# A change to a kernel

A Trainium2 kernel in raw Bass. Each change is traced through the code before it is run; then its result is given, and at the end why.

## The inputs

From the reference program:

~~~python
D_MODEL = 2048
BATCH = 1
SEQ = 256
DEPTH = 1
DEC_BATCH = 8
DEC_SEQ = 4
PAST_LEN = 2048
PAGE_SIZE = 128
HEAD_DIM = 64
A_WINDOW = 128
A_Q_HEADS = 16
A_KV_HEADS = 2
A_GROUP = A_Q_HEADS // A_KV_HEADS
B_PATTERNS = ((128, 1), (512, 4), (2048, 16))
B_N_GROUPS = 3
B_HEADS = 8
N_HEADS_TOTAL = A_Q_HEADS + B_N_GROUPS * B_HEADS
NUM_BUCKETS = 32
REL_MAX_DIST = 2048
BLOCK = 128
D_FF = -(-8 * D_MODEL // (3 * 256)) * 256
ALPHA = (2 * DEPTH) ** 0.25
BETA = (8 * DEPTH) ** -0.25
SCALE = HEAD_DIM ** -0.5
LN_EPS = 1e-5
A_OUT_W = A_Q_HEADS * HEAD_DIM
A_KV_W = A_KV_HEADS * HEAD_DIM
B_QKV_W = B_N_GROUPS * B_HEADS * HEAD_DIM
B_OUT_W = B_HEADS * HEAD_DIM
SPLIT_POINTS = (A_OUT_W, A_OUT_W + A_KV_W, A_OUT_W + 2 * A_KV_W, A_OUT_W + 2 * A_KV_W + B_QKV_W, A_OUT_W + 2 * A_KV_W + 2 * B_QKV_W, A_OUT_W + 2 * A_KV_W + 3 * B_QKV_W, A_OUT_W + 2 * A_KV_W + 3 * B_QKV_W + D_MODEL)
IN_W = A_OUT_W + 2 * A_KV_W + 3 * B_QKV_W + 2 * D_MODEL
def setup_inputs(seed: int = 0) -> dict:
    key = jax.random.key(seed)
    ks = jax.random.split(key, 20)
    def nrm(k, shape, scale=1.0):
        return jax.random.normal(k, shape, jnp.float32) * scale
    return {
        'x_prompt': nrm(ks[0], (BATCH, SEQ, D_MODEL)),
        'x_sample': nrm(ks[1], (DEC_BATCH, DEC_SEQ, D_MODEL)),
        'cache_a': nrm(ks[2], (DEPTH, DEC_BATCH, min(A_WINDOW, PAST_LEN), 2, A_KV_HEADS, HEAD_DIM)),
        'cache_b1': nrm(ks[3], (DEPTH, DEC_BATCH, min(B_PATTERNS[0][0], PAST_LEN), 2, B_HEADS, HEAD_DIM)),
        'cache_b2': nrm(ks[4], (DEPTH, DEC_BATCH, min(B_PATTERNS[1][0], PAST_LEN), 2, B_HEADS, HEAD_DIM)),
        'cache_b3': nrm(ks[5], (DEPTH, DEC_BATCH, min(B_PATTERNS[2][0], PAST_LEN), 2, B_HEADS, HEAD_DIM)),
        'rel_bias': nrm(ks[6], (NUM_BUCKETS, N_HEADS_TOTAL), 0.5),
        'w_in': nrm(ks[7], (DEPTH, D_MODEL, IN_W), D_MODEL ** -0.5),
        'a_sink': nrm(ks[8], (DEPTH, A_Q_HEADS), 0.5),
        'w_oa': nrm(ks[9], (DEPTH, A_OUT_W, D_MODEL), A_OUT_W ** -0.5),
        'w_ob': nrm(ks[10], (DEPTH, B_OUT_W, D_MODEL), B_OUT_W ** -0.5),
        'w_out': nrm(ks[11], (DEPTH, D_MODEL, D_MODEL), BETA * D_MODEL ** -0.5),
        'ln1_g': 1.0 + nrm(ks[12], (DEPTH, D_MODEL), 0.05),
        'ln1_b': nrm(ks[13], (DEPTH, D_MODEL), 0.02),
        'w_ffn_in': nrm(ks[14], (DEPTH, D_MODEL, 2 * D_FF), D_MODEL ** -0.5),
        'w_ffn_out': nrm(ks[15], (DEPTH, D_FF, D_MODEL), BETA * D_FF ** -0.5),
        'ln2_g': 1.0 + nrm(ks[16], (DEPTH, D_MODEL), 0.05),
        'ln2_b': nrm(ks[17], (DEPTH, D_MODEL), 0.02),
    }
def setup_inputs(seed=0):
    import zlib
    import numpy as np
    out = dict(_drawn_inputs(seed))
    spreads = {}
    factors = {'a_sink': 26.102, 'ln1_b': 2.672, 'ln2_b': 2.83}
    for name, (base, spread) in spreads.items():
        noise = np.random.default_rng([zlib.crc32(name.encode()), seed]).standard_normal(out[name].shape)
        drawn = base * np.exp(spread * noise) if base else spread * noise
        out[name] = jnp.asarray(drawn.astype(out[name].dtype))
    for name, factor in factors.items():
        out[name] = (out[name] * factor).astype(out[name].dtype)
    return out
~~~

## The kernel

This version passes the check below. Parts that the changes do not touch are left out, as marked.

~~~python
import math
from contextlib import ExitStack
import numpy as np
import concourse.bass as bass
from concourse import mybir
F32 = mybir.dt.float32
F32R = mybir.dt.float32r
ALU = mybir.AluOpType
ACT = mybir.ActivationFunctionType
AX = mybir.AxisListType.X
P = 128
D = 2048
SEQ = 256
DB, DS = 8, 4
NS = DB * DS
T = SEQ + NS
KT = D // P
DH = 64
QH, KVH = 16, 2
BH, BG = 8, 3
# ... lines 21 to 24 left out
NH = QH + BG * BH
BUCKETS = 32
# ... lines 27 to 30 left out
LOW = -3.0e38
# ... lines 32 to 36 left out
NKEY_B = 3 * P + 3 * NS
NKEY_A = P + NS
# ... lines 39 to 43 left out
def constants():
# ... lines 45 to 68 left out
    for r in range(P):
        b4, t = r // 32, r % DS
        for bb in range(2):
# ... lines 72 to 77 left out
            for k in range(NS):
                kb, kt = k // DS, k % DS
# ... lines 80 to 89 left out
    def __init__(self, chunk0, tile0, set0, groups, chunks, tiles=4, sets=1):
        self.chunk0, self.tile0, self.set0, self.groups, self.chunks = chunk0, tile0, set0, groups, chunks
        self.tiles, self.sets = tiles, sets
    def after(self, groups, chunks, tiles=4, sets=1):
# ... lines 94 to 113 left out
UNITS = [[(h, "a", h, 0)] for h in range(QH)] + \
        [[(QH + BG * h + g, "b", h, g) for g in range(BG)] for h in range(BH)]
TABLE_ROWS = [h for h in range(QH)] + [QH + BH * g + h for h in range(BH) for g in range(BG)]
def build(nc, x_prompt, x_sample, cache_a, cache_b1, cache_b2, cache_b3, rel_bias, w_in, a_sink, w_oa,
# ... lines 118 to 125 left out
    with ExitStack() as ctx:
        base = (nc.sbuf_base + 63) // 64 * 64
        def at(name, shape, offset, dt=F32):
            return nc.alloc_sbuf_tensor_at(name, shape, dt, offset=base + offset)
# ... lines 130 to 136 left out
        xs_p = at("xs_p", [P, 2, D], R1)
        xs_s = at("xs_s", [NS, D], R1 + 16384)
        QB = at("QB", [P, 12, T], R1)
        KB = at("KB", [P, 12, T], R1 + 12 * TB)
        QA = at("QA", [P, 8, T], R1 + 24 * TB)
        KD = at("KD", [P, 2, T], R1 + 32 * TB)
        GT = at("GT", [P, 32, T], R1)
        R2 = 125184
        VTOK = at("VTOK", [P, 2, BG, 512], R2)
        VAT = at("VAT", [P, 2, P], R2 + 12288)
        PTB = at("PTB", [P, BG, 2, P], R2)
# ... lines 148 to 150 left out
        C1 = at("C1", [P, 2, 512], R2 + 8192)
        CA = at("CA", [P, 2, P], R2 + 12288)
        R3 = 138496
# ... lines 154 to 170 stand in the diff
        OHP = at("OHP", [BUCKETS, 384], R5)
        TZ = at("TZ", [NH, 384], R5 + 1536)
        VST = at("VST", [P, 2, DS, 512], R5)
        OHB = at("OHB", [P, NKEY_B], R5)
        OHA = at("OHA", [P, NKEY_A], R5 + 1920)
        RELT = at("RELT", [P, 5, P], R5 + 2560)
        BIB = at("BIB", [P, 2, NKEY_B], R5 + 16384)
# ... lines 178 to 180 left out
        QAS = at("QAS", [64, 2, DB, 8, DS], 195328)
        SRB = at("SRB", [P, 2, NKEY_B], 197376)
        SRA = at("SRA", [P, 2, 2, NKEY_A], 201216)
        BIA = at("BIA", [P, 2, 2, NKEY_A], 203776)
# ... lines 185 to 195 left out
        X1H = at("X1H", [P, KT, T], 49152, F32R)
        X1L = at("X1L", [P, KT, T], 67584, F32R)
# ... lines 198 to 204 left out
        R6 = 208704
        ident = at("ident", [P, P], R6)
        ones = at("ones", [P, P], R6 + 512)
        LNP = at("LNP", [P, 4, KT], R6 + 1024)
# ... lines 209 to 219 stand in the diff
        SES = at("SES", [P, 6], R6 + 1824)
        SRL = at("SRL", [P, 6], R6 + 1856)
        WARM = at("WARM", [P, 1], R6 + 1888)
        lnrow = at("lnrow", [64, P], R6 + 1920)
        ROWSEL = at("ROWSEL", [8, P], R6 + 2432)
        QLO = at("QLO", [64, 8, NS], R6 + 3072)
        SINK2 = at("SINK2", [8, 2], R6 + 2944)
# ... lines 227 to 233 stand in the diff
        pb_ready, pb_free = sem("pb_ready"), sem("pb_free")
        xt_ready, xh_done, xl_done = sem("xt_ready"), sem("xh_done"), sem("xl_done")
        setup_pe, setup_dve = sem("setup_pe"), sem("setup_dve")
        tz_out = sem("tz_out")
        ft_ready, ft_turned, ft_copied, tok_ready = sem("ft_ready"), sem("ft_turned"), sem("ft_copied"), sem("tok_ready")
        tok_out = sem("tok_out"); toka_out = sem("toka_out"); kv_out = sem("kv_out")
        new_out = sem("new_out"); copy_out = sem("copy_out")
        unit_in = [sem("unit_in0"), sem("unit_in1")]
        unit_done = sem("unit_done"); prod_done = sem("prod_done")
        kd_in = sem("kd_in"); qas_in = sem("qas_in"); qas_own = sem("qas_own")
        bias_in = [sem(f"bias_in{i}") for i in range(4)]
        s_ready, s_read, m_ready, nm_ready, e_ready, p_ready = (
            sem("s_ready"), sem("s_read"), sem("m_ready"), sem("nm_ready"), sem("e_ready"), sem("p_ready"))
        t_ready, pt_ready, pt_used, o_read = sem("t_ready"), sem("pt_ready"), sem("pt_used"), sem("o_read")
        chain = sem("chain")
        relt_zero, relt_done, qbd_zero, qbd_done = sem("relt_zero"), sem("relt_done"), sem("qbd_zero"), sem("qbd_done")
        samp_in = sem("samp_in"); vn_in = sem("vn_in")
        rowbias_pe, rowbias_done = sem("rowbias_pe"), sem("rowbias_done")
        ck_in = [sem("ck_in0"), sem("ck_in1")]
        kts_pe = sem("kts_pe"); kts_ready = sem("kts_ready"); kts_used = sem("kts_used")
        rows_ready, rows_m, rows_e, rows_p = sem("rows_ready"), sem("rows_m"), sem("rows_e"), sem("rows_p")
        rt_pe, rt_done = sem("rt_pe"), sem("rt_done")
        v_in = [sem("v_in0"), sem("v_in1")]
        v_used = sem("v_used"); cv_in = [sem("cv_in0"), sem("cv_in1")]; cv_used = sem("cv_used")
        os_read = sem("os_read")
        oth_done, otl_done = sem("oth_done"), sem("otl_done")
        mix_done, mh_done, ml_done = sem("mix_done"), sem("mh_done"), sem("ml_done")
        ax_done, sq_done, sum_done, sum_pe, mu_done, cen_done, var_done, sd_done, nrm_done, y_done, x1h_done, x1l_done, x1l_rest = (
            sem("ax_done"), sem("sq_done"), sem("sum_done"), sem("sum_pe"), sem("mu_done"), sem("cen_done"), sem("var_done"),
            sem("sd_done"), sem("nrm_done"), sem("y_done"), sem("x1h_done"), sem("x1l_done"), sem("x1l_rest"))
        sg_done, hh_done, hl_done = sem("sg_done"), sem("hh_done"), sem("hl_done")
        yt_pe, yt_done, y_out = sem("yt_pe"), sem("yt_done"), sem("y_out")
        block = ctx.enter_context(nc.Block())
        def loop(eng, ph, body):
            start = 0
            if ph.chunk0 == 0:
# ... lines 270 to 276 left out
        def u_made(eng, which, n):
            eng.wait_ge(tile_free, (PH_OUT, PH_F2[1])[which].tile0 - FREE0 + n + 1)
        def known_below(value, limit):
# ... lines 280 to 288 stand in the diff
                    sp.wait_ge(lo_done, c - RING + 1)
                dst = raw[k % RING][:, :]
                if shape:
                    dst = dst.rearrange(*shape[0], **shape[1])
                sp.dma_start(dst, src).then_inc(raw_in[k % RING], 16)
            def rows(w):
                return w.rearrange("(k p) e -> p k e", p=P)
            two = (("p (k e) -> p k e",), {"k": 2})
            four = (("p (k e) -> p k e",), {"k": 4})
            win = rows(w_in[0])
# ... lines 299 to 304 stand in the diff
                chunk(PH_KVA, 0, k, win[:, 4 * k:4 * k + 4, C_KVA:C_KVA + 256], four)
                if k == 0:
                    sp.dma_start(lnrow[0:16, :], ln1_g[0].rearrange("(k p) -> k p", p=P)).then_inc(ln_in, 16)
                    sp.dma_start(lnrow[16:32, :], ln1_b[0].rearrange("(k p) -> k p", p=P)).then_inc(ln_in, 16)
                    sp.dma_start(lnrow[32:48, :], ln2_g[0].rearrange("(k p) -> k p", p=P)).then_inc(ln_in, 16)
                    sp.dma_start(lnrow[48:64, :], ln2_b[0].rearrange("(k p) -> k p", p=P)).then_inc(ln_in, 16)
# ... lines 311 to 313 left out
            loop(sp, PH_GATE, gates)
            def merge(i):
                for s in range(2):
                    cols = bass.ds(1024 * i + 512 * s, 512)
# ... lines 318 to 338 left out
            for q in range(4):
                c = slice(512 * q, 512 * q + 512)
                sp.wait_ge(yt_done, 4 * q + 4)
                sp.dma_start(y_p[0].rearrange("(n p) d -> p n d", p=P)[:, :, c], YT[:, :, c]).then_inc(y_out, 16)
                sp.dma_start(y_s.rearrange("b t d -> (b t) d")[:, c], YTS[:, c]).then_inc(y_out, 16)
            sp.wait_ge(y_out, 128)
        @block.gpsimd
        def _(pool):
            for t in range(DS):
                pool.dma_start(REL4[32 * t:32 * t + 32, :], rel_bias).then_inc(const_in, 16)
            pool.dma_start(OHP[:, :], ohp).then_inc(const_in, 16)
            pool.dma_start(TZ[:, :], maskp).then_inc(const_in, 16)
            pool.dma_start(SINKB[:, :], bass.AP(a_sink.tensor, 0, [[0, P], [1, QH]])).then_inc(const_in, 16)
            pool.dma_start(ROWSEL[:, :], rowsel).then_inc(const_in, 16)
            for kv in range(2):
                pool.dma_start(SINK2[:, kv:kv + 1], bass.AP(a_sink.tensor, 8 * kv, [[1, 8], [1, 1]])).then_inc(const_in, 16)
# ... lines 355 to 390 left out
            for b in range(8):
# ... lines 392 to 397 left out
                if b < 6:
                    pool.wait_ge(tok_ready, 4 * (b + 4))
# ... lines 400 to 414 left out
            pool.wait_ge(tok_ready, 38)
# ... lines 416 to 419 left out
            for kv in range(2):
                pool.dma_start(na_s[0, :, 124:128, kv].rearrange("b t h d -> b t (h d)"),
                               toka_dram[kv].rearrange("(b t) f -> b t f", b=DB)).then_inc(new_out, 16)
            pool.dma_start(VNA[:, :], toka_dram[1]).then_inc(vn_in, 16)
            pool.wait_ge(kv_out, 16 * 8)
            for n, row in enumerate(TABLE_ROWS):
                if n >= 4:
                    pool.wait_ge(s_read, n - 3)
                pool.dma_start(BIAS[:, n % 4, :], bass.AP(tz_dram.tensor, row * 384, [[1, P], [1, 256]])
                               ).then_inc(bias_in[n % 4], 16)
            pool.wait_ge(unit_done, 32)
# ... lines 431 to 436 left out
            for s, h0 in enumerate((QH, QH + BH, QH + 2 * BH, 0, BH)):
                for t in range(DS):
                    q = slice(32 * t, 32 * t + 32)
                    dst = RELT[q, s, :].rearrange("p (b h t) -> p b h t", b=4, t=DS)[:, :, :, t]
# ... lines 441 to 450 stand in the diff
                        h = 2 * pr + hf
# ... lines 452 to 457 stand in the diff
                pool.dma_start(C1[:, b % 2, :], cache_b1[0, b, :, 0].rearrange("p h d -> p (h d)")).then_inc(ck_in[b % 2], 16)
                pool.dma_start(CA[:, b % 2, :], cache_a[0, b, :, 0].rearrange("p h d -> p (h d)")).then_inc(ck_in[b % 2], 16)
# ... lines 460 to 466 stand in the diff
                    pool.dma_start(VST[:, g - 1], caches[g][0, b].rearrange("(n r) k h d -> n r k (h d)", r=DIL[g])[:, 0:4, 1, :]
                                   ).then_inc(v_in[g - 1], 16)
                if b >= 2:
                    pool.wait_ge(cv_used, b - 1)
                pool.dma_start(C1[:, b % 2, :], cache_b1[0, b, :, 1].rearrange("p h d -> p (h d)")).then_inc(cv_in[b % 2], 16)
                pool.dma_start(CA[:, b % 2, :], cache_a[0, b, :, 1].rearrange("p h d -> p (h d)")).then_inc(cv_in[b % 2], 16)
            def slab_after(ph, n0):
                def body(i):
                    pool.wait_ge(chunk_used, ph.chunk0 + ph.chunks * i + 1)
                    copy_b3(i + n0)
# ... lines 477 to 489 left out
        def _(act):
            def split(ph, i, k):
                c = ph.chunk0 + ph.chunks * i + k + AHEAD
# ... lines 493 to 495 left out
                act.wait_ge(raw_in[s], 16 * (ph.chunk0 // RING + ph.chunks // RING * i + (k + AHEAD) // RING + 1))
                if not known_below(c, RING):
                    act.wait_ge(chunk_used, c - RING + 1)
                nc.scalar.activation(whi[s][:, :], raw[s][:, :], ACT.Copy).then_inc(hi_done, 1)
# ... lines 500 to 507 stand in the diff
                which, value = ph.tile_done(i, 0, m, ph.chunks - 1)
                act.wait_ge((tile_ready, chunk_used)[which], value)
                return bank[m]
            def project(kind, ph, i):
                n0 = ph.tile0 + 4 * i
                def evacuate(m):
                    src = tile(ph, i, m)
                    if not known_below(n0 + m, 4):
                        act.wait_ge(ft_turned, 36 if kind == "qa" else n0 + m - 3)
                        act.wait_ge(ft_copied, {"q": n0 + m - 3, "k": n0 + m - 3, "v": 24, "qa": 4 * i + m + 21}[kind])
                    nc.scalar.activation(FT[:, m, :], src[:, 0:T], ACT.Copy,
                                         scale=SCALE if kind in ("q", "qa") else 1.0)\
                        .then_inc(ft_ready, 1)
                def token_rows(m):
                    act.wait_ge(ft_turned, n0 + m + 1)
# ... lines 523 to 527 left out
                    nc.scalar.activation(TOKS[:, bass.ds(i, 1), m * P:m * P + P].rearrange("p g f -> p (g f)"),
                                         b[0:NS, 256:384], ACT.Copy).then_inc(tok_ready, 1)
# ... lines 530 to 547 left out
            nc.scalar.activation(KAF[:, :], bank[0][:, 0:T], ACT.Copy).then_inc(ft_ready, 1)
            tile(PH_KVA, 0, 1)
            act.wait_ge(ft_copied, 29)
            nc.scalar.activation(FT[:, 0, :], bank[1][:, 0:T], ACT.Copy).then_inc(ft_ready, 1)
            for m in range(2):
                act.wait_ge(ft_turned, 36 + m + 1)
# ... lines 554 to 564 stand in the diff
                    nc.scalar.activation(ES[:, s, :], NM[:, s, :], ACT.Exp, bias=SINKB[:, u:u + 1]).then_inc(e_ready, 1)
            def turned(n):
                act.wait_ge(t_ready, n + 1)
                if n >= 3:
# ... lines 569 to 585 stand in the diff
                                     accum_out=SLS[:, r:r + 1]).then_inc(rows_e, 1)
            act.wait_ge(rows_m, 6)
            for r in range(2, 6):
                v = SRA[:, (r - 2) // 2, r % 2, :]
                nc.scalar.activation(v, v, ACT.Exp, bias=SNM[:, r:r + 1], accum_out=SLS[:, r:r + 1]).then_inc(rows_e, 1)
                nc.scalar.activation(SES[:, r:r + 1], SNM[:, r:r + 1], ACT.Exp,
                                     bias=SINKR[:, r % 2:r % 2 + 1]).then_inc(rows_e, 1)
            act.wait_ge(rt_pe, 1)
            nc.scalar.activation(PTB[:, :, 0, :], bank[4][:, 0:384].rearrange("p (g r) -> p g r", g=3), ACT.Copy)
            nc.scalar.activation(PTB[:, :, 1, :], bank[5][:, 0:384].rearrange("p (g r) -> p g r", g=3), ACT.Copy)
            nc.scalar.activation(PTN[:, 0, :], bank[4][0:96, 384:512], ACT.Copy)
            nc.scalar.activation(PTN[:, 1, :], bank[5][0:96, 384:512], ACT.Copy)
            act.wait_ge(rt_pe, 2)
            nc.scalar.activation(PTA[:, :, :, :], bank[6][:, :].rearrange("p (b k r) -> p k b r", b=2, k=2), ACT.Copy)
            nc.scalar.activation(PTNA[:, :, :, :], bank[7][0:NS, :].rearrange("p (b k r) -> p k b r", b=2, k=2),
                                 ACT.Copy).then_inc(rt_done, 1)
# ... lines 602 to 609 left out
            for n in range(3):
                act.wait_ge(os_read, 1)
                nc.scalar.activation(OTH[:, 4 * n:4 * n + 4, :], OT[:, 4 * n:4 * n + 4, :], ACT.Copy).then_inc(oth_done, 1)
            def merge(i):
                for k in range(12):
                    split(PH_MERGE, i, k)
                    if k % 6 == 5:
                        s = k // 6
                        for m in range(4):
                            n = 8 * i + 4 * s + m
                            act.wait_ge(mix_done, n + 1)
                            nc.scalar.activation(MH[:, bass.ds(n, 1), :].rearrange("p n t -> p (n t)"), MT[:, m, :],
                                                 ACT.Copy).then_inc(mh_done, 1)
# ... lines 623 to 649 left out
            for half in range(2):
                def ffn_in(i, half=half):
# ... lines 652 to 660 left out
                    for j in range(2):
                        act.wait_ge(tile_free, ph.tile0 - FREE0 + 4 * i + 2 + j + 1)
                        nc.scalar.activation(HH[:, bass.ds(2 * i + j, 1), :].rearrange("p n t -> p (n t)"), HF[:, j, :],
                                             ACT.Copy).then_inc(hh_done, 1)
# ... lines 665 to 670 left out
            for k in range(KT):
# ... lines 672 to 674 left out
                nc.scalar.activation(YTS[:, k * P:k * P + P], b[0:NS, 256:384], ACT.Copy).then_inc(yt_done, 1)
        @block.vector
        def _(dve):
            count = [0]
            def link(ins):
                count[0] += 1
                ins.then_inc(chain, 1)
                dve.wait_ge(chain, count[0])
            def split(ph, i, k):
                c = ph.chunk0 + ph.chunks * i + k + AHEAD
# ... lines 685 to 688 left out
                nc.vector.tensor_tensor(wlo[s][:, :], raw[s][:, :], whi[s][:, :].bitcast(F32), ALU.subtract).then_inc(lo_done, 1)
            link(nc.vector.memset(ones[:, :], 1.0 / D))
            for k in range(KT):
# ... lines 692 to 705 stand in the diff
                dve.wait_ge(unit_in[j % 2], 64 * b + 32 * (j // 2) + 32)
                if not known_below(n, 1):
                    dve.wait_ge(unit_done, n)
# ... lines 709 to 712 left out
                nc.vector.tensor_reduce(dst, PROD[:, :].rearrange("p (t h d) -> p t h d", t=2, h=BH),
                                        AX, ALU.add).then_inc(unit_done, 1)
            def project(kind, ph, i):
                n0 = ph.tile0 + 4 * i
                b = None if kind == "q" else i + {"k": 0, "v": 3, "qa": 6}[kind]
# ... lines 718 to 721 left out
                if kind != "v":
                    dst = {"q": QB, "k": KB, "qa": QA}[kind]
                    for m in range(4):
                        dve.wait_ge(ft_ready, n0 + m + 1)
                        d = dst[:, bass.ds(4 * i + m, 1), :].rearrange("p n t -> p (n t)")
                        if kind == "k":
                            nc.vector.tensor_copy(d, FT[:, m, :]).then_inc(ft_copied, 1)
                        else:
# ... lines 730 to 735 stand in the diff
            loop(dve, PH_QA, lambda i: project("qa", PH_QA, i))
            dve.wait_ge(ft_copied, 32)
            for par in range(2):
# ... lines 739 to 741 left out
                for kv in range(2):
                    nc.vector.tensor_copy(QAS[:, kv, :, par:8:2, :].rearrange("p b g t -> p g b t"),
                                          src[:, 4 * kv:4 * kv + 4, :].rearrange("p g (b t) -> p g b t", t=DS)).then_inc(qas_own, 1)
# ... lines 745 to 762 stand in the diff
                if len(blocks) == 1:
                    nc.vector.tensor_scalar(NM[:, s, :], MX[:, s, :, 0], SINKB[:, u:u + 1], -1.0, ALU.max, ALU.mult)\
                        .then_inc(nm_ready, 1)
# ... lines 766 to 779 stand in the diff
                dve.wait_ge(pt_used, UNITS[2 * pair + 1][-1][0] + 1)
                nc.vector.tensor_copy(OT[:, pair, 0:SEQ].rearrange("p (n c) -> p n c", n=2),
                                      bank[5 + pair % 2][:, 0:SEQ].rearrange("p (n c) -> p n c", n=2)[:, :, ::-1])\
# ... lines 783 to 791 stand in the diff
                        dve.wait_ge(toka_out, 32)
                        dve.wait_ge(tok_out, 16 * 9)
                        dve.wait_ge(kd_in, 64)
                    output(u // 2 - 1)
            output(len(UNITS) // 2 - 1)
            dve.wait_ge(samp_in, 64)
            dve.wait_ge(rowbias_pe, 1)
            for bb in range(2):
                ins = nc.vector.tensor_tensor(BIB[:, bb, :], bank[6][:, 0:NKEY_B], BIB[:, bb, :], ALU.add)
                if bb == 1:
                    ins.then_inc(rowbias_done, 1)
            for bb in range(2):
                ins = nc.vector.tensor_tensor(BIA[:, bb, :, :], bank[7][:, 0:2 * NKEY_A].rearrange("p (k n) -> p k n", k=2),
                                              BIA[:, bb, :, :], ALU.add)
                if bb == 1:
                    ins.then_inc(rowbias_done, 1)
            dve.wait_ge(rowbias_done, 2)
# ... lines 809 to 830 left out
            for hf in range(2):
                q = slice(64 * hf, 64 * hf + 64)
                nc.vector.tensor_copy(OT[q, 8:12, SEQ:T], bank[4][q, 0:256].rearrange("p (r h n) -> p r h n", r=4, h=2)[:, :, hf, :])
                ins = nc.vector.tensor_copy(OT[q, 0:8, SEQ:T], bank[5][q, 0:256].rearrange("p (r n) -> p r n", r=8))
            ins.then_inc(os_read, 1)
# ... lines 836 to 928 left out
            for half in range(2):
# ... lines 930 to 950 left out
                for k in range(44):
                    split(PH_F2[half], 0, k)
                    if k % 11 == 10:
                        j = k // 11
                        for m in range(4):
# ... lines 956 to 958 left out
                            nc.vector.scalar_tensor_tensor(out=U[:, n, :], in0=U[:, n, :], scalar=ALPHA if half == 0 else 1.0,
                                                           in1=bank[m][:, 0:T], op0=ALU.mult, op1=ALU.add).then_inc(tile_free, 1)
# ... lines 961 to 967 left out
        def _(pe):
            def mm(out, lhsT, rhs, start, stop, **kw):
                return nc.tensor.matmul(out, lhsT, rhs, start=start, stop=stop, **kw)
            def turn(out, in_, n=P):
                return nc.tensor.transpose(out, in_, ident[0:n, 0:n])
            def chunk_products(ph, i, k, k0, hi, lo, banks, first, last, free_wait=None, after=None, kk=2, m_n=4, ready=None):
# ... lines 974 to 977 left out
                for m in range(m_n):
                    if first and free_wait:
                        free_wait(m)
                    for q in range(kk):
# ... lines 982 to 985 left out
                        mm(out, a, hi[:, k0 + q, :], st, False)
                        mm(out, a, lo[:, k0 + q, :], False, False)
                        ins = mm(out, b, hi[:, k0 + q, :], False, sp_)
                    if last and m < m_n - 1:
                        ins.then_inc(ready or tile_ready, 1)
                    if last and after and m:
                        after(m - 1)
# ... lines 993 to 1011 stand in the diff
                    if ph.chunk0 < PH_GATE.chunk0:
                        if not known_below(n, 4):
                            pe.wait_ge(ft_ready, n - 3)
                    elif not known_below(n, FREE0 + 4):
                        pe.wait_ge(tile_free, n - FREE0 - 3)
                return wait
            def project(kind, ph, i):
                n0 = ph.tile0 + 4 * i
                def rows(m):
# ... lines 1021 to 1034 stand in the diff
            loop(pe, PH_QA, lambda i: project("qa", PH_QA, i))
            for k in range(4):
                chunk_products(PH_KVA, 0, k, 4 * k, XH, XL, 0, k == 0, k == 3, free_wait(PH_KVA, 0), None, 4, 2)
            for m in range(2):
                pe.wait_ge(ft_ready, 44 + m + 1)
                if m == 0:
                    pe.wait_ge(tok_ready, 36)
                b = bank[4 + m]
                f = KAF[:, :] if m == 0 else FT[:, 0, :]
                turn(b[:, 0:P], f[:, 0:P])
                turn(b[:, P:2 * P], f[:, P:2 * P])
                turn(b[0:NS, 256:384], f[:, SEQ:T]).then_inc(ft_turned, 1)
            def scores(u):
                for n, kind, h, g in UNITS[u]:
                    if n >= 3:
                        pe.wait_ge(s_read, n - 2)
                    q = slice(64 * (h % 2), 64 * (h % 2) + 64)
                    if kind == "a":
                        qt, kt = QA[q, h // 2, :], KD[q, h // 8, :]
                    else:
                        qt, kt = QB[q, 4 * g + h // 2, :], KB[q, 4 * g + h // 2, :]
                    b = bank[n % 3]
                    mm(b[:, 0:128], qt[:, 0:128], kt[:, 0:128], True, True)
                    mm(b[:, 128:384], qt[:, 128:256], kt[:, 0:256], True, True).then_inc(s_ready, 1)
            def turns(u, n, j):
# ... lines 1060 to 1066 stand in the diff
            def values(u, n, kind, h, g, first, last):
                pe.wait_ge(pt_ready, n + 1)
                pair = u // 2
                if first and u % 2 == 0 and pair >= 2:
                    pe.wait_ge(o_read, pair - 1)
                q = slice(64 * (h % 2), 64 * (h % 2) + 64)
                o = bank[5 + pair % 2]
                if kind == "a":
# ... lines 1075 to 1077 left out
                mm(o[q, 0:256], v[0], PT[:, n % 3, 0:256], first, False, skip_group_check=True)
                ins = mm(o[q, 128:256], v[1], PT[:, n % 3, 256:384], False, last, skip_group_check=True)
                ins.then_inc(pt_used, 1)
                return ins
            pe.wait_ge(kd_in, 64)
# ... lines 1083 to 1092 stand in the diff
                        values(*todo)
                    todo = (u, n, kind, h, g, j == 0, j == len(UNITS[u]) - 1)
            values(*todo)
# ... lines 1096 to 1098 left out
            for g in range(BG):
                mm(bank[6][:, g * P:g * P + P], RELT[:, g, :], OHB[:, g * P:g * P + P], True, True)
                mm(bank[6][:, 3 * P + NS * g:3 * P + NS * g + NS], RELT[:, g, :],
                   OHB[:, 3 * P + NS * g:3 * P + NS * g + NS], True, True)
# ... lines 1103 to 1128 stand in the diff
                    turn(bank[bb][:, g * P:g * P + P], ST[:, g - 1, P * bb:P * bb + P])
                for g in range(BG):
                    for pr in range(4):
                        mm(bank[bb][:, 3 * P + NS * g:3 * P + NS * g + NS],
                           QBD[:, g, pr, 4 * bb:4 * bb + 4, :].rearrange("p b r -> p (b r)"),
                           KB[:, 4 * g + pr, SEQ:T], pr == 0, pr == 3)
                for kv in range(2):
                    qs = QAS[:, kv, 4 * bb:4 * bb + 4].rearrange("p b g t -> p (b g t)")
                    ins = mm(bank[2 + bb][:, kv * NKEY_A + P:(kv + 1) * NKEY_A], qs, KD[0:64, kv, SEQ:T], True, True)
            ins.then_inc(rows_ready, 1)
            pe.wait_ge(rows_p, 6)
            for bb in range(2):
                for g in range(BG):
                    turn(bank[4 + bb][:, g * P:g * P + P], SRB[:, bb, g * P:g * P + P])
                ins = turn(bank[4 + bb][0:96, 384:512], SRB[:, bb, 384:480])
            ins.then_inc(rt_pe, 1)
            for bb in range(2):
                for kv in range(2):
                    n = 2 * bb + kv
                    turn(bank[6][:, n * P:n * P + P], SRA[:, bb, kv, 0:P])
                    ins = turn(bank[7][0:NS, n * P:n * P + P], SRA[:, bb, kv, P:NKEY_A])
            ins.then_inc(rt_pe, 1)
# ... lines 1151 to 1164 left out
            def cached_values(b):
# ... lines 1166 to 1172 left out
                for par in range(2):
                    for kv in range(2):
                        ins = mm(bank[5][64 * par:64 * par + 64, 128 * kv:128 * kv + 128].rearrange("p (g n) -> p g n", g=4)[:, :, c],
# ... lines 1176 to 1179 left out
                for g in (1, 2):
                    pe.wait_ge(v_in[g - 1], 16 * (b + 1))
                    for t in range(DS):
                        for pr in range(4):
                            ins = mm(bank[4][:, 64 * pr:64 * pr + 64].rearrange("p (h n) -> p h n", h=2)[:, :, 4 * b + t],
# ... lines 1185 to 1193 left out
            def merge(i):
                for s in range(2):
                    n0 = 8 * i + 4 * s
# ... lines 1197 to 1264 left out
~~~

## The check

Each version is built for the chip and then run in the instruction-level simulator with its race detector on. The run must end, and the outputs must be finite and agree with the reference within bounds. A version can fail by a data race, a semaphore race, a deadlock, NaN or inf, wrong values, a read of memory that it has not written, or a refusal by the build. The simulator fills memory that was never written with NaN and refuses most reads of bytes that still belong to an earlier tile.

## Change 1, to the kernel above

~~~diff
--- before.py
+++ after.py
@@ -154,17 +154,17 @@
         KTOK = at("KTOK", [P, 2, BG, 512], R3)
         KAT = at("KAT", [P, 2, P], R3 + 12288)
         BIAS = at("BIAS", [P, 4, 256], R3)
-        SP_ = at("SP_", [P, 2, BG, 384], R3 + 4096)
+        R5 = 170240
+        SPS = [at(f"SP{s}", [P, BG, 384], o) for s, o in enumerate((R3 + 4096, R3 + 8704, R5 + 5120, R5 + 9728))]
         PT = at("PT", [P, 3, 384], R3 + 13312)
         QBD = at("QBD", [P, BG, 4, DB, 32], R3)
-        KTS = at("KTS", [P, 2, 512], R3 + 12288)
+        KTS = [at("KTS0", [P, 2, 512], R3 + 12288), at("KTS1", [P, 2, 512], R5 + 5120)]
         R4 = 156416
         OT = at("OT", [P, 12, T], R4)
         TOKS = at("TOKS", [NS, BG, 512], R4)
         TOKA = at("TOKA", [NS, 2, P], R4 + 6144)
         FT = at("FT", [P, 4, T], R4 + 7168)
         KAF = at("KAF", [P, T], R4 + 7168 + 4 * TB)
-        R5 = 170240
         KST = at("KST", [P, 2, 2, 512], R5)
         QST = at("QST", [P, 2, 2, 512], R5 + 8192)
         PROD = at("PROD", [P, 1024], R5 + 16384)
@@ -209,11 +209,11 @@
         REL4 = at("REL4", [P, NH], R6 + 1280)
         SINKB = at("SINKB", [P, QH], R6 + 1440)
         SINKR = at("SINKR", [P, 2], R6 + 1504)
-        NM = at("NM", [P, 2, 2], R6 + 1536)
-        MX = at("MX", [P, 2, 2, BG], R6 + 1568)
-        LS = at("LS", [P, 2, 2], R6 + 1632)
-        ES = at("ES", [P, 2, 2], R6 + 1664)
-        RL = at("RL", [P, 2, 2], R6 + 1696)
+        NM = at("NM", [P, 4, 2], R6 + 1536)
+        MX = at("MX", [P, 4, 2, BG], R6 + 2976)
+        LS = at("LS", [P, 4, 2], R6 + 1632)
+        ES = at("ES", [P, 4, 2], R6 + 1664)
+        RL = at("RL", [P, 4, 2], R6 + 1696)
         SMX = at("SMX", [P, 6], R6 + 1728)
         SNM = at("SNM", [P, 6], R6 + 1760)
         SLS = at("SLS", [P, 6], R6 + 1792)
@@ -227,7 +227,7 @@
         bank = [ctx.enter_context(nc.psum_tensor(f"bank{i}", [P, 512], F32)) for i in range(8)]
         def sem(name):
             return ctx.enter_context(nc.semaphore(name))
-        x_in = sem("x_in"); const_in = sem("const_in"); ln_in = sem("ln_in")
+        x_in = [sem(f"x_in{q}") for q in range(4)]; const_in = sem("const_in"); ln_in = sem("ln_in")
         raw_in = [sem(f"raw_in{s}") for s in range(RING)]
         hi_done, lo_done, chunk_used = sem("hi_done"), sem("lo_done"), sem("chunk_used")
         tile_ready, tile_free = sem("tile_ready"), sem("tile_free")
@@ -280,9 +280,13 @@
             return isinstance(value, int) and value < limit
         @block.sync
         def _(sp):
-            sp.dma_start(xs_p[:, :, :], x_prompt[0].rearrange("(n p) d -> p n d", p=P)).then_inc(x_in, 16)
-            sp.dma_start(xs_s[:, :], x_sample.rearrange("b t d -> (b t) d")).then_inc(x_in, 16)
-            sp.dma_start(ident[:, :], ident_in).then_inc(x_in, 16)
+            def x_piece(q):
+                c = slice(512 * q, 512 * q + 512)
+                sp.dma_start(xs_p[:, :, c], x_prompt[0].rearrange("(n p) d -> p n d", p=P)[:, :, c]).then_inc(x_in[q], 16)
+                sp.dma_start(xs_s[:, c], x_sample.rearrange("b t d -> (b t) d")[:, c]).then_inc(x_in[q], 16)
+            sp.dma_start(ident[:, :], ident_in).then_inc(x_in[0], 16)
+            x_piece(0)
+            x_piece(1)
             def chunk(ph, i, k, src, shape=None):
                 c = ph.chunk0 + ph.chunks * i + k
                 if not known_below(c, RING):
@@ -299,6 +303,8 @@
             for ph, col in ((PH_QB, C_QB), (PH_KB, C_QB + 1536), (PH_VB, C_QB + 3072), (PH_QA, C_QA)):
                 def body(i, ph=ph, col=col):
                     for k in range(8):
+                        if known_below(ph.chunk0 + ph.chunks * i, 1) and k in (1, 2):
+                            x_piece(k + 1)
                         chunk(ph, i, k, win[:, 2 * k:2 * k + 2, bass.ds(col + 512 * i, 512)], two)
                 loop(sp, ph, body)
             for k in range(4):
@@ -441,10 +447,13 @@
                     nc.gpsimd.tensor_copy(dst, REL4[q, h0:h0 + 8].unsqueeze(1).broadcast_to([32, 4, 8])
                                           ).then_inc(relt_done, 1)
             pool.wait_ge(relt_done, 20)
-            pool.wait_ge(pt_used, 40)
-            nc.gpsimd.memset(QBD[:, :, :, :, :], 0.0).then_inc(qbd_zero, 1)
-            pool.wait_ge(qbd_zero, 1)
+            pool.wait_ge(s_read, 40)
+            pool.wait_ge(t_ready, UNITS[21][-1][0] + 1)
             for g in range(BG):
+                if g:
+                    pool.wait_ge(qbd_done, 8 * g)
+                nc.gpsimd.memset(QBD[:, g], 0.0).then_inc(qbd_zero, 1)
+                pool.wait_ge(qbd_zero, g + 1)
                 for pr in range(4):
                     for hf in range(2):
                         q = slice(64 * hf, 64 * hf + 64)
@@ -452,6 +461,7 @@
                         nc.gpsimd.tensor_copy(QBD[q, g, pr, :, 4 * h:4 * h + 4],
                                               QB[q, 4 * g + pr, SEQ:T].rearrange("p (b t) -> p b t", t=DS)
                                               ).then_inc(qbd_done, 1)
+            pool.wait_ge(pt_used, 40)
             for b in range(DB):
                 if b >= 2:
                     pool.wait_ge(kts_pe, b - 1)
@@ -460,7 +470,7 @@
             for b in range(DB):
                 if b == 0:
                     pool.wait_ge(rowbias_done, 2)
-                    pool.wait_ge(kts_pe, 8)
+                    pool.wait_ge(kts_used, 8)
                 for g in (1, 2):
                     if b >= 1:
                         pool.wait_ge(v_used, 2 * b + g - 2)
@@ -500,8 +510,8 @@
             for k in range(KT):
                 act.wait_ge(xt_ready, k + 1)
                 nc.scalar.activation(XH[:, k, :], bank[4 + k % 4][:, 0:T], ACT.Copy).then_inc(xh_done, 1)
-                if k >= KT - 3:
-                    c = k - KT + 3
+                if k >= 7 and k % 4 == 3:
+                    c = (k - 7) // 4
                     act.wait_ge(raw_in[c], 16)
                     nc.scalar.activation(whi[c][:, :], raw[c][:, :], ACT.Copy).then_inc(hi_done, 1)
             def tile(ph, i, m):
@@ -554,11 +564,11 @@
                 nc.scalar.activation((KAT, VAT)[m][:, :, :], bank[4 + m][:, 0:256].rearrange("p (n f) -> p n f", n=2), ACT.Copy)
                 nc.scalar.activation(TOKA[:, m, :], bank[4 + m][0:NS, 256:384], ACT.Copy).then_inc(tok_ready, 1)
             def exponentials(u):
-                blocks, s = UNITS[u], u % 2
+                blocks, s = UNITS[u], u % 4
                 act.wait_ge(nm_ready, u + 1)
                 for qb in range(2):
                     cols = slice(0, 128) if qb == 0 else slice(128, 384)
-                    v = SP_[:, s, 0:len(blocks), cols]
+                    v = SPS[s][:, 0:len(blocks), cols]
                     ins = nc.scalar.activation(v, v, ACT.Exp, bias=NM[:, s, qb:qb + 1], accum_out=LS[:, s, qb:qb + 1])
                     ins.then_inc(e_ready, 1)
                 if len(blocks) == 1:
@@ -569,17 +579,19 @@
                     act.wait_ge(pt_used, n - 2)
                 nc.scalar.activation(PT[:, n % 3, :], bank[3 + n % 2][:, 0:384], ACT.Copy).then_inc(pt_ready, 1)
             exponentials(0)
+            exponentials(1)
             for u in range(len(UNITS)):
-                if u + 1 < len(UNITS):
-                    exponentials(u + 1)
+                if u + 2 < len(UNITS):
+                    exponentials(u + 2)
                 for n, *_ in UNITS[u]:
                     turned(n)
             for b in range(DB):
                 act.wait_ge(kts_pe, b + 1)
-                if b >= 1:
-                    act.wait_ge(kts_used, b)
-                nc.scalar.activation(KTS[:, 0, :], bank[4][:, 0:512], ACT.Copy)
-                nc.scalar.activation(KTS[0:64, 1, 0:256], bank[5][0:64, 0:256], ACT.Copy).then_inc(kts_ready, 1)
+                if b >= 2:
+                    act.wait_ge(kts_used, b - 1)
+                kt, b0 = KTS[b % 2], 4 + 2 * (b % 2)
+                nc.scalar.activation(kt[:, 0, :], bank[b0][:, 0:512], ACT.Copy)
+                nc.scalar.activation(kt[0:64, 1, 0:256], bank[b0 + 1][0:64, 0:256], ACT.Copy).then_inc(kts_ready, 1)
             for r in range(2):
                 act.wait_ge(rows_m, r + 1)
                 nc.scalar.activation(SRB[:, r, :], SRB[:, r, :], ACT.Exp, bias=SNM[:, r:r + 1],
@@ -692,14 +704,15 @@
                 dve.wait_ge(xh_done, k + 1)
                 nc.vector.tensor_tensor(XL[:, k, :], bank[4 + k % 4][:, 0:T], XH[:, k, :].bitcast(F32),
                                         ALU.subtract).then_inc(xl_done, 1)
-                if k >= KT - 3:
-                    c = k - KT + 3
+                if k >= 7 and k % 4 == 3:
+                    c = (k - 7) // 4
                     dve.wait_ge(hi_done, c + 1)
                     nc.vector.tensor_tensor(wlo[c][:, :], raw[c][:, :], whi[c][:, :].bitcast(F32), ALU.subtract).then_inc(lo_done, 1)
-            dve.wait_ge(setup_pe, 1)
-            dve.wait_ge(const_in, 16 * 10)
-            nc.vector.tensor_tensor(TZ[:, :], bank[3][0:NH, 0:384], TZ[:, :], ALU.add).then_inc(setup_dve, 1)
-            link(nc.vector.tensor_copy(SINKR[:, :], bank[3][:, 400:402]))
+            def head_bias():
+                dve.wait_ge(setup_pe, 1)
+                dve.wait_ge(const_in, 16 * 10)
+                nc.vector.tensor_tensor(TZ[:, :], bank[4][0:NH, 0:384], TZ[:, :], ALU.add).then_inc(setup_dve, 1)
+                nc.vector.tensor_copy(SINKR[:, :], bank[4][:, 400:402]).then_inc(setup_dve, 1)
             def unit(b, j):
                 n = 4 * b + j
                 g, t0 = 1 + j // 2, 2 * (j % 2)
@@ -730,6 +743,8 @@
                             nc.vector.tensor_copy(d[:, 0:SEQ].rearrange("p (n c) -> p n c", n=2),
                                                   FT[:, m, 0:SEQ].rearrange("p (n c) -> p n c", n=2)[:, :, ::-1])
                             nc.vector.tensor_copy(d[:, SEQ:T], FT[:, m, SEQ:T]).then_inc(ft_copied, 1)
+                if known_below(n0, 1):
+                    head_bias()
             loop(dve, PH_QB, lambda i: project("q", PH_QB, i))
             loop(dve, PH_KB, lambda i: project("k", PH_KB, i))
             loop(dve, PH_VB, lambda i: project("v", PH_VB, i))
@@ -745,18 +760,20 @@
             for k in range(4):
                 split(PH_KVA, 0, k)
             def logits(u):
-                blocks, s = UNITS[u], u % 2
-                if u >= 2:
-                    dve.wait_ge(t_ready, UNITS[u - 2][-1][0] + 1)
+                blocks, s = UNITS[u], u % 4
+                if u >= 4:
+                    dve.wait_ge(t_ready, UNITS[u - 4][-1][0] + 1)
                 if u == 0:
                     dve.wait_ge(kv_out, 16 * 8)
+                if u == 2:
+                    dve.wait_ge(unit_done, 32)
                 for j, (n, *_) in enumerate(blocks):
                     dve.wait_ge(s_ready, n + 1)
                     dve.wait_ge(bias_in[n % 4], 16 * (n // 4 + 1))
                     b = bank[n % 3]
-                    nc.vector.tensor_tensor_reduce(SP_[:, s, j, 0:128], b[:, 0:128], BIAS[:, n % 4, 128:256], 1.0, LOW,
+                    nc.vector.tensor_tensor_reduce(SPS[s][:, j, 0:128], b[:, 0:128], BIAS[:, n % 4, 128:256], 1.0, LOW,
                                                    ALU.add, ALU.max, MX[:, s, 0, j:j + 1]).then_inc(m_ready, 1)
-                    nc.vector.tensor_tensor_reduce(SP_[:, s, j, 128:384], b[:, 128:384], BIAS[:, n % 4, :], 1.0, LOW,
+                    nc.vector.tensor_tensor_reduce(SPS[s][:, j, 128:384], b[:, 128:384], BIAS[:, n % 4, :], 1.0, LOW,
                                                    ALU.add, ALU.max, MX[:, s, 1, j:j + 1]).then_inc(s_read, 1)
                 dve.wait_ge(m_ready, blocks[-1][0] + 1)
                 dve.wait_ge(s_read, blocks[-1][0] + 1)
@@ -766,14 +783,14 @@
                 else:
                     nc.vector.tensor_reduce(NM[:, s, :], MX[:, s, :, :], AX, ALU.max, negate=True).then_inc(nm_ready, 1)
             def normalise(u):
-                blocks, s = UNITS[u], u % 2
+                blocks, s = UNITS[u], u % 4
                 dve.wait_ge(e_ready, 3 * (u + 1) if u < QH else 3 * QH + 2 * (u - QH + 1))
                 if len(blocks) == 1:
                     link(nc.vector.tensor_tensor(LS[:, s, :], LS[:, s, :], ES[:, s, :], ALU.add))
                 link(nc.vector.reciprocal(RL[:, s, :], LS[:, s, :]))
                 for qb in range(2):
                     cols = slice(0, 128) if qb == 0 else slice(128, 384)
-                    v = SP_[:, s, 0:len(blocks), cols]
+                    v = SPS[s][:, 0:len(blocks), cols]
                     ins = nc.vector.tensor_scalar(v, v, RL[:, s, qb:qb + 1], None, ALU.mult)
                     ins.then_inc(p_ready, 1)
             def output(pair):
@@ -783,9 +800,10 @@
                     .then_inc(o_read, 1)
             dve.wait_ge(const_in, 16 * 10)
             logits(0)
+            logits(1)
             for u in range(len(UNITS)):
-                if u + 1 < len(UNITS):
-                    logits(u + 1)
+                if u + 2 < len(UNITS):
+                    logits(u + 2)
                 normalise(u)
                 if u % 2 == 0 and u:
                     if u == 2:
@@ -993,19 +1011,15 @@
                 ins.then_inc(chunk_used, 1)
                 if last and after:
                     after(m_n - 1)
-            pe.wait_ge(x_in, 48)
-            for k in range(KT):
+            def x_turn(k):
+                if k % 4 == 0:
+                    pe.wait_ge(x_in[k // 4], 32 if k else 48)
                 if k >= 4:
                     pe.wait_ge(xl_done, k - 3)
                 b = bank[4 + k % 4]
                 turn(b[:, 0:P], xs_p[:, 0, k * P:k * P + P])
                 turn(b[:, P:2 * P], xs_p[:, 1, k * P:k * P + P])
                 turn(b[:, 2 * P:T], xs_s[:, k * P:k * P + P], NS).then_inc(xt_ready, 1)
-            pe.wait_ge(const_in, 16 * 10)
-            mm(bank[3][:, 400:402], ROWSEL[:, :], SINK2[:, :], True, True)
-            mm(bank[3][0:NH, 0:384], REL4[0:32, :], OHP[:, :], True, True).then_inc(setup_pe, 1)
-            pe.wait_ge(chain, 2)
-            pe.wait_ge(xl_done, KT)
             def free_wait(ph, i, s=0):
                 def wait(m):
                     n = ph.tile0 + ph.tiles * (ph.sets * i + s) + m
@@ -1021,14 +1035,25 @@
                     pe.wait_ge(ft_ready, n0 + m + 1)
                     if not known_below(n0, 4):
                         pe.wait_ge(tok_ready, n0 + m - 3)
+                        if kind == "q":
+                            pe.wait_ge(setup_dve, 2)
                     b = bank[4 + m]
                     if kind in ("k", "v"):
                         turn(b[:, 0:P], FT[:, m, 0:P])
                         turn(b[:, P:2 * P], FT[:, m, P:2 * P])
                     turn(b[0:NS, 256:384], FT[:, m, SEQ:T]).then_inc(ft_turned, 1)
                 for k in range(8):
+                    if known_below(n0, 1):
+                        for t in (range(8), range(8, 12), range(12, 16), (), (), (), (), ())[k]:
+                            x_turn(t)
+                        pe.wait_ge(xl_done, 2 * k + 2)
                     chunk_products(ph, i, k, 2 * k, XH, XL, 0, k == 0, k == 7, free_wait(ph, i),
                                    rows if kind != "qa" else None)
+                if known_below(n0, 1):
+                    pe.wait_ge(const_in, 16 * 10)
+                    pe.wait_ge(tok_ready, 1)
+                    mm(bank[4][:, 400:402], ROWSEL[:, :], SINK2[:, :], True, True)
+                    mm(bank[4][0:NH, 0:384], REL4[0:32, :], OHP[:, :], True, True).then_inc(setup_pe, 1)
             loop(pe, PH_QB, lambda i: project("q", PH_QB, i))
             loop(pe, PH_KB, lambda i: project("k", PH_KB, i))
             loop(pe, PH_VB, lambda i: project("v", PH_VB, i))
@@ -1060,7 +1085,7 @@
                 pe.wait_ge(p_ready, 2 * u + 2)
                 if n >= 2:
                     pe.wait_ge(pt_ready, n - 1)
-                b, s = bank[3 + n % 2], SP_[:, u % 2, j, :]
+                b, s = bank[3 + n % 2], SPS[u % 4][:, j, :]
                 turn(b[:, 0:128], s[:, 0:128])
                 turn(b[:, 128:256], s[:, 128:256])
                 turn(b[:, 256:384], s[:, 256:384]).then_inc(t_ready, 1)
@@ -1083,10 +1108,11 @@
             pe.wait_ge(tok_ready, 38)
             pe.wait_ge(ft_copied, 32)
             scores(0)
+            scores(1)
             todo = None
             for u in range(len(UNITS)):
-                if u + 1 < len(UNITS):
-                    scores(u + 1)
+                if u + 2 < len(UNITS):
+                    scores(u + 2)
                 for j, (n, kind, h, g) in enumerate(UNITS[u]):
                     turns(u, n, j)
                     if todo:
@@ -1103,26 +1129,35 @@
             for kv in range(2):
                 ins = mm(bank[7][:, kv * NKEY_A:kv * NKEY_A + NKEY_A], RELT[:, 3 + kv, :], OHA[:, :], True, True)
             ins.then_inc(rowbias_pe, 1)
-            pe.wait_ge(qbd_done, 24)
-            pe.wait_ge(qas_own, 4)
-            pe.wait_ge(pt_ready, 40)
-            for b in range(DB):
+            def cached_keys(b):
                 pe.wait_ge(ck_in[b % 2], 32 * (b // 2 + 1))
-                if b >= 1:
-                    pe.wait_ge(kts_ready, b)
+                if b == 1:
+                    pe.wait_ge(rowbias_done, 2)
+                if b >= 2:
+                    pe.wait_ge(kts_ready, b - 1)
+                b0 = 4 + 2 * (b % 2)
                 for pr in range(4):
-                    turn(bank[4][:, pr * P:pr * P + P], C1[:, b % 2, pr * P:pr * P + P])
+                    turn(bank[b0][:, pr * P:pr * P + P], C1[:, b % 2, pr * P:pr * P + P])
                 for kv in range(2):
-                    ins = turn(bank[5][0:64, kv * P:kv * P + P], CA[:, b % 2, 64 * kv:64 * kv + 64])
+                    ins = turn(bank[b0 + 1][0:64, kv * P:kv * P + P], CA[:, b % 2, 64 * kv:64 * kv + 64])
                 ins.then_inc(kts_pe, 1)
+            def cached_logits(b):
                 pe.wait_ge(kts_ready, b + 1)
-                r, bb = slice(32 * (b % 4), 32 * (b % 4) + 32), b // 4
+                r, bb, kt = slice(32 * (b % 4), 32 * (b % 4) + 32), b // 4, KTS[b % 2]
                 for pr in range(4):
-                    mm(bank[bb][r, 0:P], QBD[:, 0, pr, b, :], KTS[:, 0, pr * P:pr * P + P], pr == 0, pr == 3)
+                    mm(bank[bb][r, 0:P], QBD[:, 0, pr, b, :], kt[:, 0, pr * P:pr * P + P], pr == 0, pr == 3)
                 for kv in range(2):
                     qs = QAS[:, kv, b].rearrange("p g t -> p (g t)")
-                    ins = mm(bank[2 + bb][r, kv * NKEY_A:kv * NKEY_A + P], qs, KTS[0:64, 1, kv * P:kv * P + P], True, True)
+                    ins = mm(bank[2 + bb][r, kv * NKEY_A:kv * NKEY_A + P], qs, kt[0:64, 1, kv * P:kv * P + P], True, True)
                 ins.then_inc(kts_used, 1)
+            cached_keys(0)
+            pe.wait_ge(qbd_done, 8)
+            pe.wait_ge(qas_own, 4)
+            for b in range(DB):
+                if b + 1 < DB:
+                    cached_keys(b + 1)
+                cached_logits(b)
+            pe.wait_ge(qbd_done, 24)
             pe.wait_ge(unit_done, 32)
             for bb in range(2):
                 for g in (1, 2):
~~~

### Trace

1. Hunks in order.
 - Layout: `SP_` becomes four `SPS` buffers (two in R3, two in R5); `KTS` becomes two buffers; `R5` is defined earlier.
 - Statistics: `NM, MX, LS, ES, RL` get four slots; `MX` moves to R6+2976.
 - Input: `x_in` becomes four semaphores; x arrives in four column pieces, two of them between weight chunks.
 - Pool: `QBD` is cleared and filled per g behind `s_read` and `t_ready`; `pt_used` 40 moves below it; the VST load waits for `kts_used` 8.
 - ACT and DVE setup: chunks 0, 1, 2 are split after k = 7, 11, 15; head bias moves to bank 4 after the first q tile group.
 - PE: x transposes are interleaved with the first chunks; the head-bias matmuls follow; `setup_dve` 2 is awaited in `rows`.
 - Attention: lookahead of two units on PE, ACT and DVE.
 - Cached keys: bank pairs 4/5 and 6/7 alternate, as does KTS.

2. R3 and R5 bytes. One SPS is 3·384·4 = 4608. SPS0 is R3+4096..8704, SPS1 8704..13312, where PT begins. SPS2 is R5+5120..9728, SPS3 9728..14336. OHB (1920 B), OHA (640 B) and RELT (2560 B) end exactly at R5+5120, and BIB starts at 16384. KTS1 is R5+5120..9216. The name `R5` precedes its first use.

3. R6 bytes. NM takes 32 B at 1536, LS 1632..1664, ES ..1696, RL ..1728, which meets SMX. MX takes 4·2·3·4 = 96 B: 2976..3072, meeting QLO; SINK2 has ended by 2952. No overlap.

4. SPS2 and SPS3 over KST/QST. Do staged cache rows still live there? The first write is `logits(2)`, behind `dve.wait_ge(unit_done, 32)`, which counts every unit reduction. Those follow the DMAs awaited by `unit_in`. Pool fills OHB and RELT after its own `unit_done` 32, below byte 5120. The locations in lines 178 to 180 are not printed.

5. x pieces. `x_in[0]` gets ident plus two DMAs, so 48 is the full total; the others get 32. Each wait asks for everything sent so far, so no partial count passes. Pieces 2 and 3 are issued before chunks 1 and 2, behind no SP wait if RING exceeds 2, and three chunks were preloaded before.

6. First projection by hand. PE at k=0 runs x_turn 0..7; x_turn 7 needs `xl_done` 4. It then waits `xl_done` 2 and chunk 0, which ACT and DVE split after tile 7: both reachable. At k=1, turns 8..11 are followed by chunk 1, split after tile 11. At k=2, turns 12..15, chunk 2 split after tile 15. At k=7 `xl_done` 16 is required before `rows` writes banks 4 to 7, so the setup readers have left them. Chunk k reads tiles 2k and 2k+1, covered by 2k+2. QB overwrites xs_p, but DVE writes it after `ft_ready`, which depends on matmuls behind every x transpose; PE matmuls complete in program order.

7. Head bias. Pool issues 4+1+1+1+1+2 = 10 constant DMAs, equal to 16·10. PE waits `tok_ready` 1, so ACT has read bank 4 of m=0; banks 5 to 7 are not touched. Could the next group's turn overwrite bank 4 before DVE reads it? For i ≥ 1 with kind "q", `pe.wait_ge(setup_dve, 2)` stands before the turn. Could DVE hang in `head_bias`? PE's matmuls need only ACT's evacuation and constants, both independent of later DVE splits. The two matmuls use columns 400:402 and 0:384; the second clears bits, not data, so the sink values survive.

8. Removed waits there. `chain` 2 on PE went away; `link` keeps its own count, and SINKR no longer contributes. `ones` finishes before any later DVE work because its link waits. SINKR's reader on ACT comes after `rows_m`, far behind PE's `setup_dve` 2. The TZ store in Pool is in left-out lines; a wait for `setup_dve` 1 would still mean the TZ add, since DVE is FIFO.

9. Depth-two loop, deadlock question. PE at u: scores(u+2), turns(u). DVE at u: logits(u+2), normalise(u). ACT at u: exponentials(u+2), turned(u).
 - u=0: scores n=0,1,2 need no read. DVE makes logits 0,1,2, waiting for nothing from turns.
 - u=16: scores(18) covers n=22..24; n=24 needs `s_read` 22, which is unit 17's last (n=21), made at DVE iteration 15. logits(18) needs `t_ready` of unit 14, past.
 - u=21: scores(23) is n=37..39; n=39 needs 37, unit 22's last (n=36), made at iteration 20.
 - `output` at even u waits `pt_used` for unit u−1; PE issues that as `todo` after the first turn of u, enabled by the preceding normalise(u).
 
 No cycle appears.

10. Slot reuse. logits(u+4) rewrites SPS, NM and MX after normalise(u), which awaited `e_ready`, and after `t_ready` of unit u. LS and ES are rewritten by ACT after `nm_ready` of u+4, later on DVE than normalise(u). All four slots are covered.

11. QBD early fill. g=0 occupies R3..4096, which is BIAS: `s_read` 40 closes it. g=1,2 reach 12288, inside SPS0 and SPS1, last used by units 20 and 21. UNITS[21] ends at n=33, and `t_ready` 34 is awaited. PT starts at 13312, untouched. Each g waits for the previous eight copies and for its memset, so `qbd_done` 8 can mean only g=0 and no Q7 core ordering is assumed. QB is only read. C1/CA, over VTOK/VAT, still load behind `pt_used` 40.

12. Cached keys. The removed `pt_ready` 40 protected bank 4 (n=39). The last `values(*todo)` itself waits `pt_ready` 40 on PE. Bank 5 held pair 10, read by `output(10)`; bank 6 held pair 11. Lines 1096 to 1098 come between and are left out; the rowbias writes to bank 6 need output(11), and the old code's bank 5 had the same printed waits.

13. Key loop values. cached_keys(1) writes banks 6/7 after `rowbias_done` 2. cached_keys(2) waits `kts_ready` 1, so bank 4/5 was copied for b=0. cached_keys(7) waits 6, covering b=5. ACT at b=2 waits `kts_used` 1; at b=7, 6, covering b=5: right slot. KTS0 (R3+12288) covers SPS1's tail and PT, both read by PE before `kts_pe` 1. KTS1 covers SPS2, read by unit 22's turns earlier on PE. DVE reaches rowbias without `kts` semaphores, so no cycle.

14. VST spans R5..R5+16384, over KTS1. `kts_used` 8 covers its last read, and `rowbias_done` 2 covers OHB and RELT. The g=1,2 blocks of QBD are read only after `qbd_done` 24.

15. Weighing. No printed line gives a fault. The riskiest new access is the QBD clear while units 22 and 23 still run, closed by `pool.wait_ge(t_ready, UNITS[21][-1][0] + 1)` with `s_read` 40. Next is bank 4 in head bias, closed by `setup_dve` 2. The remaining doubt sits in the unprinted waits and addresses. The forecast is a pass.

Verdict before the run: it passes the check (chance of passing: 85 in 100).

### Result

The version passed the check.

## Why change 1 passed

A near version failed with a data race:

~~~text
RaceCondition: Serialization hazard (Pool instruction with Q7 core 0 writing SBUF partitions 64-79 then Pool instruction with Q7 core 4 writing SBUF partitions 64-79): the earlier instruction is Pool instruction #197 and engine Pool is only synchronized with Pool instructions through #189 when the current instruction issues; two Q7 cores both reading, or both writing, the same 16 SBUF partitions at the same time can corrupt data and hang the Pool engine (seen on trn2 hardware). Make the Pool engine wait for the earlier instruction's completion before it issues the current one.
Earlier instruction:
[cut]
~~~

From that version to this one:

~~~diff
--- before.py
+++ after.py
@@ -451,4 +451,6 @@
             pool.wait_ge(t_ready, UNITS[21][-1][0] + 1)
             for g in range(BG):
+                if g:
+                    pool.wait_ge(qbd_done, 8 * g)
                 nc.gpsimd.memset(QBD[:, g], 0.0).then_inc(qbd_zero, 1)
                 pool.wait_ge(qbd_zero, g + 1)
@@ -460,4 +462,5 @@
                                               QB[q, 4 * g + pr, SEQ:T].rearrange("p (b t) -> p b t", t=DS)
                                               ).then_inc(qbd_done, 1)
+            pool.wait_ge(pt_used, 40)
             for b in range(DB):
                 if b >= 2:
~~~

The per-g refill of `QBD` was the easiest place to break. The copies with `hf` = 1 start at partition 64. Q7 cores are counted from an operand's start partition, so core 0 writes 64-79 there. The next `memset(QBD[:, g], 0.0)` starts at partition 0, so core 4 writes 64-79. The bytes differ from one g to the next, but two cores write the same 16 partitions.

The rule comes from the message: Pool must wait for the earlier instruction's completion before it issues the later one. The GPSIMD page agrees that consecutive Pool instructions are no barrier between cores.

The near version lacked `pool.wait_ge(qbd_done, 8 * g)` between groups. Its message names core 0 then core 4 on 64-79, with Pool synchronised through #189 while #197 was open. The gap of eight matches one memset followed by 4·2 = 8 copies, so #197 is likely the last copy of a group. The added wait asks for 8 before g = 1 and 16 before g = 2, all copies issued so far. `pool.wait_ge(qbd_zero, g + 1)` orders each memset before its own copies. In the kernel before the change, one memset covered all of `QBD` ahead of every copy, so no memset followed a copy.

On a chip. No chip run of this version is shown, and a pass in the simulator leaves that open.

The trace in hindsight. The forecast was right. Step 11 decided it: it notes that each g waits for the previous eight copies and for its memset, and that no Q7 core ordering is assumed. It never works out the clash of core 0 with core 4 on 64-79, and step 15 ranks another wait as the riskiest. Step 12 closes bank 5 partly on "the old code's bank 5 had the same printed waits"; a printed line closes it, since the turns of unit 23 wait `p_ready` 48, which DVE reaches only after `output(10)`. Steps 4, 8 and 12 lean on left-out lines; the pass settles those doubts for the simulator only.

To carry over. When one whole-buffer Pool memset is split into per-group memsets between copies that start at partition 64, check that each memset waits for the copies before it, even where the bytes are disjoint, because a different Q7 core may serve the same 16 partitions.
